# A change to a kernel

A Trainium2 kernel in Tile. Each change is traced through the code before it is run; then its result is given, and at the end why.

## The inputs

From the reference program:

~~~python
D_MODEL = 1024
BATCH = 1
SEQ = 256
DEPTH = 2
GRID_W = 64
CTX_LEN = 256
MLSTM_HEADS = 4
MLSTM_HEAD_DIM = D_MODEL // MLSTM_HEADS
D_MLSTM = MLSTM_HEADS * MLSTM_HEAD_DIM
MLSTM_CHUNK = 64
QK_CONV = 5
N_GATES = 2 * 2 * MLSTM_HEADS
FOURIER_GROUPS = 4
D_FOURIER = D_MODEL
FOURIER_GROUP_DIM = D_FOURIER // FOURIER_GROUPS
D_CONV = D_MODEL
DW_KERNEL = 31
D_FF = 2816
N_BRANCH = 3
D_BRANCH = D_MODEL
ALPHA = (2 * DEPTH) ** 0.25
BETA = (8 * DEPTH) ** -0.25
LN_EPS = 1e-5
IN_SIZES = (D_MLSTM, D_MLSTM, D_MLSTM, N_GATES, D_MLSTM, D_FOURIER, D_CONV, D_CONV, N_BRANCH * D_MODEL)
N_IN = sum(IN_SIZES)
N_QKVG = 3 * D_MLSTM + N_GATES
kernel_name = "hybrid_mlstm_fnet_conformer_prefix_dit"
_drawn_inputs = setup_inputs
def setup_inputs(seed: int = 0) -> dict:
    key = jax.random.key(seed)
    ks = jax.random.split(key, 24)
    nrm = lambda k, s: jax.random.normal(k, s, dtype=jnp.float32)
    i_bias = 0.1 * nrm(ks[10], (DEPTH, 2, 1, MLSTM_HEADS))
    f_bias = jnp.linspace(3.0, 6.0, MLSTM_HEADS, dtype=jnp.float32) + 0.1 * nrm(ks[11], (DEPTH, 2, 1, MLSTM_HEADS))
    return {
        "x": nrm(ks[0], (BATCH, SEQ, D_MODEL)),
        "c": nrm(ks[1], (BATCH, D_MODEL)),
        "ctx": nrm(ks[2], (BATCH, CTX_LEN, D_MODEL)),
        "c_ctx": nrm(ks[3], (D_MODEL,)),
        "w_ada": nrm(ks[4], (DEPTH, D_MODEL, 9 * D_MODEL)) * (0.5 * D_MODEL ** -0.5),
        "b_ada": 0.02 * nrm(ks[5], (DEPTH, 9 * D_MODEL)),
        "ln_g": 1.0 + 0.02 * nrm(ks[6], (DEPTH, 3, D_MODEL)),
        "ln_b": 0.02 * nrm(ks[7], (DEPTH, 3, D_MODEL)),
        "ffn_w1": nrm(ks[8], (DEPTH, 2, D_MODEL, D_FF)) * D_MODEL ** -0.5,
        "ffn_w3": nrm(ks[9], (DEPTH, 2, D_MODEL, D_FF)) * D_MODEL ** -0.5,
        "ffn_w2": nrm(ks[12], (DEPTH, 2, D_FF, D_MODEL)) * (D_FF ** -0.5 * BETA),
        "w_in": nrm(ks[13], (DEPTH, D_MODEL, N_IN)) * D_MODEL ** -0.5,
        "b_gates": jnp.concatenate([i_bias, f_bias], axis=2).reshape(DEPTH, N_GATES),
        "qk_conv_w": nrm(ks[14], (DEPTH, QK_CONV, 2 * D_MLSTM)) * QK_CONV ** -0.5,
        "mh_norm_g": 1.0 + 0.02 * nrm(ks[15], (DEPTH, D_MLSTM)),
        "dw_w": nrm(ks[16], (DEPTH, DW_KERNEL, D_CONV)) * DW_KERNEL ** -0.5,
        "dw_b": 0.02 * nrm(ks[17], (DEPTH, D_CONV)),
        "conv_norm_g": 1.0 + 0.02 * nrm(ks[18], (DEPTH, D_CONV)),
        "conv_norm_b": 0.02 * nrm(ks[19], (DEPTH, D_CONV)),
        "w_branch": nrm(ks[20], (DEPTH, N_BRANCH, D_BRANCH, D_MODEL)) * D_BRANCH ** -0.5,
        "w_out": nrm(ks[21], (DEPTH, D_MODEL, D_MODEL)) * (D_MODEL ** -0.5 * BETA),
    }
def setup_inputs(seed=0):
    import zlib
    import numpy as np
    out = dict(_drawn_inputs(seed))
    spreads = {}
    factors = {'ctx': 2.706,
     'c_ctx': 3.442,
     'b_ada': 5.534,
     'mh_norm_g': 49.999,
     'dw_b': 8.0,
     'conv_norm_g': 38.649,
     'conv_norm_b': 36.773}
    for name, (base, spread) in spreads.items():
        noise = np.random.default_rng([zlib.crc32(name.encode()), seed]).standard_normal(out[name].shape)
        drawn = base * np.exp(spread * noise) if base else spread * noise
        out[name] = jnp.asarray(drawn.astype(out[name].dtype))
    for name, factor in factors.items():
        out[name] = (out[name] * factor).astype(out[name].dtype)
    return out
~~~

## The kernel

This version passes the check below. Parts that the changes do not touch are left out, as marked.

~~~python
import math
from contextlib import ExitStack
import numpy as np
import concourse.bass as bass
from concourse import mybir
F32 = mybir.dt.float32
F32R = mybir.dt.float32r
AF = mybir.ActivationFunctionType
ALU = mybir.AluOpType
PSUM = bass.MemoryType.PSUM
L = 2
P = 128
D = 1024
KT = 8
TX = 256
NH = 4
DH = 256
FF = 2816
FT = 22
GROUPS = [range(0, 6), range(6, 14), range(14, 22)]
QKC = 5
DWC = 31
ALPHA = (2 * L) ** 0.25
EPS = 1e-5
GRID_W = 64
C_ADA = 0
C_LNG = 72
C_LNB = 96
C_QK = 120
C_MH = 200
C_DW = 208
C_DWB = 456
C_CNG = 464
C_CNB = 472
C_BG = 480
NPC = 481
T_Q, T_K, T_O, T_F, T_CV, T_CG, T_MG = 0, 8, 16, 24, 32, 40, 48
NST = 72
XR = slice(0, TX)
CR = slice(TX, 2 * TX)
def hybrid_kernel(tc, x, ctx, pos, cc, wada, pcol, w1, w3, w2a, w2b, wst, wv, wg, wbr, wout, dfc, dft, idn, lnrow, out):
    nc = tc.nc
    es = ExitStack()
    cst = es.enter_context(tc.tile_pool(name="cst", bufs=1))
    wp = es.enter_context(tc.tile_pool(name="wp", bufs=4))
    sp = es.enter_context(tc.tile_pool(name="sp", bufs=1))
    sm = es.enter_context(tc.tile_pool(name="sm", bufs=1))
    mmp = es.enter_context(tc.tile_pool(name="mmp", bufs=4, space=PSUM))
    atp = es.enter_context(tc.tile_pool(name="atp", bufs=4, space=PSUM))
    drp = es.enter_context(tc.tile_pool(name="drp", bufs=1, space=bass.MemoryType.DRAM))
    cnt = [0]
    def nm(s):
        cnt[0] += 1
        return f"{s}_{cnt[0]}"
    def slot(name, w=512, dt=F32):
        return sp.tile([P, 516], dt, tag="S", bufs=NS, name=nm(name))[:, :w]
    def pair(name, T):
        if T <= 256:
            t = slot(name, 512, F32R)
            return t[:, 0:T], t[:, 256:256 + T]
        return slot(name + "H", T, F32R), slot(name + "L", T, F32R)
    def aslot(name, w=512, dt=F32):
        return sp.tile([P, 516], dt, tag="A", bufs=NA, name=nm(name))[:, :w]
    def apair(name, T):
        if T <= 256:
            t = aslot(name, 512, F32R)
            return t[:, 0:T], t[:, 256:256 + T]
        return aslot(name + "H", T, F32R), aslot(name + "L", T, F32R)
    def own(name, bufs, w=512, full=512):
        return sp.tile([P, full], F32, tag=name, bufs=bufs, name=nm(name))[:, :w]
    def small(name, w, bufs=1):
        return sm.tile([P, w], F32, tag=name, bufs=bufs, name=nm(name))
    def bank(pool, name):
        return pool.tile([P, 512], F32, tag="ps", name=nm(name))
    act = nc.scalar.activation
    V = nc.vector
    PE = nc.tensor
    ident = cst.tile([P, P], F32, name="ident")
    nc.sync.dma_start(out=ident, in_=idn)
    sc = cst.tile([P, KT, 32], F32, name="sc")
    cct = cst.tile([P, KT, 2], F32, name="cct")
    nc.sync.dma_start(out=cct, in_=cc)
    pc = cst.tile([P, L, NPC], F32, name="pc")
    pw = aslot("pw", 272).rearrange("p (k c) -> p k c", k=4)
    onem = cst.tile([P, P], F32, name="onem")
    nc.gpsimd.memset(onem, 1.0 / D)
    ones = cst.tile([P, TX], F32, name="ones")
    nc.gpsimd.memset(ones, 1.0)
    mhalf = cst.tile([P, 8], F32, name="mhalf")
    nc.gpsimd.memset(mhalf, -0.5)
    nc.gpsimd.memset(sc, 0.0)
    act(sc[:, :, 0:2], cct, AF.Silu)
    pick = cst.tile([P, 2, 32], F32, name="pick")
    nc.gpsimd.memset(pick, 0.0)
    for s in range(2):
        nc.gpsimd.memset(pick[:, s, s:s + 1], 1.0)
    RT = cst.tile([P, 512], F32, name="RT")
    RM = cst.tile([P, 512], F32, name="RM")
    RMh = cst.tile([P, 512], F32R, name="RMh")
    RMl = cst.tile([P, 512], F32R, name="RMl")
    identr = cst.tile([P, P], F32R, name="identr")
    V.tensor_copy(identr, ident)
    me = cst.tile([P, 2], F32, name="me")
    nc.gpsimd.memset(RT, 0.0)
    nc.gpsimd.memset(RM, 0.0)
    nc.gpsimd.memset(me, 0.0)
    ada = [cst.tile([P, 9, 2, KT], F32, name=f"ada{l}") for l in range(L)]
    mod = [cst.tile([P, 3, 2, 2, KT], F32, name=f"mod{l}") for l in range(L)]
    lng = cst.tile([P, L, 2, 24], F32, name="lng")
    qkw = cst.tile([P, L, 80], F32, name="qkw")
    dww = cst.tile([P, L, 256], F32, name="dww")
    mhg = cst.tile([P, L, KT], F32, name="mhg")
    def col(l, c):
        return pc[:, l, c:c + 1]
    def prep_params():
        for l in range(L):
            V.tensor_scalar(lng[:, l, 0, :], pc[:, l, C_LNG:C_LNG + 24], ALPHA, None, op0=ALU.mult)
            V.tensor_scalar(lng[:, l, 1, :], pc[:, l, C_LNB:C_LNB + 24], ALPHA, None, op0=ALU.mult)
            V.tensor_copy(qkw[:, l, 0:40], pc[:, l, C_QK:C_QK + 40])
            V.tensor_scalar(qkw[:, l, 40:80], pc[:, l, C_QK + 40:C_QK + 80], DH ** -0.5, None, op0=ALU.mult)
            V.tensor_scalar(dww[:, l, 0:248], pc[:, l, C_DW:C_DW + 248], 0.5, None, op0=ALU.mult)
            V.tensor_scalar(mhg[:, l, :], pc[:, l, C_MH:C_MH + 8], 0.5, None, op0=ALU.mult)
    queue = []
    busy = [False]
    def bg(n):
        if busy[0]:
            return
        busy[0] = True
        while n > 0 and queue:
            try:
                next(queue[0])
                n -= 1
            except StopIteration:
                queue.pop(0)
        busy[0] = False
    def flush():
        while queue:
            bg(1)
    rate = [0.0]
    debt = [0.0]
    def tick():
        debt[0] += rate[0]
        n = int(debt[0])
        debt[0] -= n
        bg(n)
    def wchunk(src, w=1024):
        tick()
        with tc.high_priority(offset=PRE):
            raw = wp.tile([P, 1024], F32, tag="raw", bufs=NR, name=nm("raw"))[:, :w]
            nc.sync.dma_start(out=raw, in_=src)
            hi = wp.tile([P, 1024], F32R, tag="hi", bufs=NW, name=nm("whi"))[:, :w]
            lo = wp.tile([P, 1024], F32R, tag="lo", bufs=NW, name=nm("wlo"))[:, :w]
            act(hi, raw, AF.Copy)
            V.tensor_tensor(lo, raw, hi.bitcast(F32), op=ALU.subtract)
        return hi, lo
    def split_into(h, l, src):
        act(h, src, AF.Copy)
        V.tensor_tensor(l, src, h.bitcast(F32), op=ALU.subtract)
    def mm3(ps, W, X, ks, cs, first=True, last=True):
        n = len(ks)
        for i, kt in enumerate(ks):
            wh = W[0][:, i * P:(i + 1) * P]
            wl = W[1][:, i * P:(i + 1) * P]
            xh, xl = X[kt][0][:, cs], X[kt][1][:, cs]
            PE.matmul(ps, wh, xh, start=first and i == 0, stop=False)
            PE.matmul(ps, wh, xl, start=False, stop=False)
            PE.matmul(ps, wl, xh, start=False, stop=last and i == n - 1)
    def proj(tiles, X, nk, T, halves):
        parts = [XR, CR] if halves and T == 512 else [slice(0, T)]
        for r in parts:
            for ps, W, *x_only in tiles:
                if r == XR or not any(x_only):
                    mm3(ps[:, r], W, X, range(nk), r)
    def streams(T):
        return [(0, XR)] if T == TX else [(0, XR), (1, CR)]
    def ada_job(l, v):
        ss = range(1 if l == L - 1 and v > 4 else 2)
        for half in range(2):
            accs = [own("acc", 2) for _ in ss]
            for kt in range(0, KT, 2):
                raw = wp.tile([P, 1024], F32, tag="raw", bufs=NR, name=nm("araw"))
                nc.sync.dma_start(out=raw.rearrange("p (k c) -> p k c", k=2),
                                  in_=wada[l, kt * P:(kt + 2) * P, v * D + 512 * half:v * D + 512 * half + 512]
                                  .rearrange("(k p) c -> p k c", k=2))
                for k in range(2):
                    w = raw[:, 512 * k:512 * k + 512]
                    for s in ss:
                        c = sc[:, kt + k, s:s + 1]
                        if kt + k == 0:
                            V.tensor_scalar(accs[s], w, c, None, op0=ALU.mult)
                        else:
                            V.scalar_tensor_tensor(accs[s], w, c, accs[s], op0=ALU.mult, op1=ALU.add)
                yield
            ps = bank(atp, "adaps")
            for s in ss:
                for j in range(4):
                    PE.matmul(ps[32 * j:32 * j + 32, 0:P], pick[:, s, :], accs[s][:, j * P:(j + 1) * P],
                              start=s == 0, stop=s == ss[-1])
            rows = own("adar", 1, P, P)
            act(rows, ps[:, 0:P], AF.Copy)
            pt = bank(atp, "adat")
            PE.transpose(pt[:, 0:P], rows, ident)
            view = pt[:, 0:P].rearrange("p (j q) -> p j q", j=4)
# ... lines 204 to 208 left out
        if kind == 2 and sub != 1:
            V.tensor_scalar(ada[l][:, v, 0:len(ss), :], ada[l][:, v, 0:len(ss), :], 0.5, None, op0=ALU.mult)
        if kind == 1:
            for s in ss:
                sh, scl = ada[l][:, v - 1, s, :], ada[l][:, v, s, :]
                A, B = mod[l][:, sub, 0, s, :], mod[l][:, sub, 1, s, :]
                pl, ps_ = (l, sub - 1) if sub else (l - 1, 2)
                g = pc[:, pl, C_LNG + 8 * ps_:C_LNG + 8 * ps_ + 8]
                b = pc[:, pl, C_LNB + 8 * ps_:C_LNB + 8 * ps_ + 8]
# ... lines 218 to 223 left out
    def need(l, *vs):
        while any((l, v) not in ready_ada for v in vs):
            bg(1)
    def modcol(l, sub, which, s, dt):
        need(l, 3 * sub, 3 * sub + 1)
        return mod[l][:, sub, which, s, dt:dt + 1]
    def gatecol(l, sub, s, dt):
        need(l, 3 * sub + 2)
        return ada[l][:, 3 * sub + 2, s, dt:dt + 1]
    class Norm:
        def __init__(self):
            self.acc = {}
            self.rest = {0: [], 1: []}
        def add(self, s, y, late=False):
            if late:
                q = own("sq", 2, 256, 256)
# ... lines 240 to 251 left out
            V.tensor_tensor(a[:, 256:512], a[:, 256:512], q, op=ALU.add)
        def token_stats(self, s, pool=atp, center=None):
            ps = bank(pool, "lnps")
            for j in range(4):
# ... lines 256 to 270 left out
        def stats(self, s):
            rr = self.token_stats(s)
            pb = bank(atp, "lnb")
            for j in range(4):
                PE.matmul(pb[:, j * P:(j + 1) * P], rr[:, j:j + 1].to_broadcast([P, P]), ident, start=True, stop=True)
            bc = own("lnbc", 2)
            act(bc, pb, AF.Copy)
            return bc
    def norm_tile(bc, y):
        V.tensor_tensor(y, y, bc[:, 0:256], op=ALU.mult)
        V.tensor_tensor(y, y, bc[:, 256:512], op=ALU.add)
    def new_operand(T):
        return [pair("op", T) for _ in range(KT)]
    def modulate(src, U, dt, l, sub, s, r):
        u = own("u", 3, 256, 256)
        act(u, src, AF.Identity, scale=modcol(l, sub, 0, s, dt), bias=modcol(l, sub, 1, s, dt))
        split_into(U[dt][0][:, r], U[dt][1][:, r], u)
    def ln_close(bc, s, r, ys, nxt, U):
        for dt in range(KT):
            y = ys[dt][:, r]
            norm_tile(bc, y)
            modulate(y, U, dt, nxt[0], nxt[1], s, r)
    later = []
    def rescale(ys, l, j):
        for dt in range(KT):
            y = ys[dt]
            act(y, y, AF.Identity, scale=lng[:, l, 0, 8 * j + dt:8 * j + dt + 1],
                bias=lng[:, l, 1, 8 * j + dt:8 * j + dt + 1])
    def run_later():
        while later:
            later.pop(0)()
    class Output:
        def __init__(self):
            self.rows = []
            for n in range(4):
                t = aslot("lnrow")
                nc.sync.dma_start(out=t, in_=lnrow[:, n, :])
                self.rows.append(t)
            self.ps = [[bank(atp, "outps") for _ in range(2)] for _ in range(2)]
        def add(self, dt, y, g):
            c = dt % 4 * P
            yg = own("u", 3, 256, 256)
            act(yg, y, AF.Copy, scale=g)
            for tt in range(2):
                PE.transpose(self.ps[dt // 4][tt][:, c:c + P], yg[:, tt * P:(tt + 1) * P], ident)
        def finish(self, N):
            cent = {}
            def center(st):
                nm_ = small("nmean", 2)
                V.tensor_scalar(nm_, st[:, 0:2], -1.0, None, op0=ALU.mult)
                for hf in range(2):
                    for tt in range(2):
                        cent[hf, tt] = o = aslot("outs")
                        V.scalar_tensor_tensor(o, self.rows[hf], nm_[:, tt:tt + 1], self.ps[hf][tt],
                                               op0=ALU.mult, op1=ALU.add)
            rr = N.token_stats(0, mmp, center)
            for hf in range(2):
                for tt in range(2):
                    o = cent[hf, tt]
                    V.scalar_tensor_tensor(o, o, rr[:, tt:tt + 1], self.rows[2 + hf], op0=ALU.mult, op1=ALU.add)
                    nc.sync.dma_start(out=out[tt * P:(tt + 1) * P, hf * 512:hf * 512 + 512], in_=o)
    def residual(ps, ys, dt, l, sub, s, r, psr):
        V.scalar_tensor_tensor(ys[dt][:, r], ps[:, psr], gatecol(l, sub, s, dt), ys[dt][:, r],
                               op0=ALU.mult, op1=ALU.add)
    def closing(ys, l, sub, T, get_chunk, X, ks, nxt):
        N = Norm()
        O = Output() if nxt is None else None
        tail = TAIL if T == 512 else 0
        U = None
        for dt in range(KT - tail):
            ps = bank(mmp, "clo")
            mm3(ps[:, 0:T], get_chunk(dt), X, ks, slice(0, T))
            for s, r in streams(T):
                residual(ps, ys, dt, l, sub, s, r, r)
                N.add(s, ys[dt][:, r], T == TX and dt == KT - 1)
            if O and dt:
                O.add(dt - 1, ys[dt - 1], col(l, C_LNG + 8 * sub + dt - 1))
        bcs = {}
        if tail:
            W = {dt: get_chunk(dt) for dt in range(KT - tail, KT)}
            for s, r in streams(T):
                for dt in range(KT - tail, KT):
                    ps = bank(mmp, "clo")
                    mm3(ps[:, 0:256], W[dt], X, ks, r)
                    residual(ps, ys, dt, l, sub, s, r, slice(0, 256))
                    N.add(s, ys[dt][:, r], s == 0 and dt == KT - 1)
                bcs[s] = N.stats(s)
        if O:
            O.add(KT - 1, ys[KT - 1], col(l, C_LNG + 8 * sub + KT - 1))
            O.finish(N)
            return None
        U = new_operand(T)
        for s, r in streams(T):
            ln_close(bcs[s] if s in bcs else N.stats(s), s, r, ys, nxt, U)
        later.append(lambda y=ys: rescale(y, l, sub))
        return U
    def ffn(l, i, X, ys, T, nxt):
        sub = 2 * i
        G = {}
        def gated(fts, halves=False):
            tiles = []
            for ft in fts:
                for n, w in enumerate((w1, w3)):
                    W = ready[ft][n] if ft in ready else wchunk(w[l, i, ft])
                    tiles.append((bank(mmp, "ffps"), W))
                ready.pop(ft, None)
            proj(tiles, X, KT, T, halves)
            for n, ft in enumerate(fts):
                p1, p3 = tiles[2 * n][0], tiles[2 * n + 1][0]
                sg = aslot("sg", T)
                act(sg, p1[:, 0:T], AF.Silu)
                V.tensor_tensor(sg, p3[:, 0:T], sg, op=ALU.mult)
                G[ft] = pair("g", T) if T == TX else (aslot("gh", T, F32R), slot("gl", T, F32R))
                split_into(G[ft][0], G[ft][1], sg)
        gated([0, 1], not ready)
        run_later()
        for ft in range(2, 7):
            gated([ft])
        for gi, grp in enumerate(GROUPS):
            def chunk(dt):
                if gi == 0:
                    return wchunk(w2a[l, i, dt], 768)
                return wchunk(w2b[l, i, gi - 1, dt])
            if gi == 2:
                flush()
                U = closing(ys, l, sub, T, chunk, G, list(grp), nxt)
                break
            for dt in range(KT):
                ps = bank(mmp, "w2ps")
                mm3(ps[:, 0:T], chunk(dt), G, list(grp), slice(0, T))
                for s, r in streams(T):
                    residual(ps, ys, dt, l, sub, s, r, r)
            for ft in grp:
                del G[ft]
            for ft in range(grp[-1] + 2, min(grp[-1] + 10, FT)):
                gated([ft])
        return U
    def conv_taps(dst, src, wcols, n, T):
        dv = dst.rearrange("p (s t) -> p s t", t=TX)
        sv = src.rearrange("p (s t) -> p s t", t=TX)
        for j in range(n):
            o = j - n // 2
            if o == 0:
                continue
            a, b = max(0, -o), TX - max(0, o)
            V.scalar_tensor_tensor(dv[:, :, a:b], sv[:, :, a + o:b + o], wcols[:, j:j + 1], dv[:, :, a:b],
                                   op0=ALU.mult, op1=ALU.add)
            yield
    def mixer(l, X, ys, nxt):
        TQ = 512 if l == 0 else TX
        last = l == L - 1
        hs = drp.tile([KT, P, TQ], F32, name=f"hs{l}")
        cs = drp.tile([KT, P, TQ], F32, name=f"cs{l}")
        pg = bank(mmp, "gps")
        first = [(pg, wchunk(wg[l]))]
        early = {}
        for t in (T_K, T_K + 1, T_Q):
            early[t] = bank(atp, "qk")
            first.append((early[t], wchunk(wst[l, t]), t == T_Q and last))
        proj(first, X, KT, 512, True)
        (restore,) = later
        del later[:]
        for dt in range(KT):
            nc.sync.dma_start(out=hs[dt], in_=ys[dt][:, 0:TQ])
        gs = aslot("gs")
        act(gs, pg, AF.Identity, bias=col(l, C_BG))
        lf = aslot("lf")
        mn = aslot("mn")
        act(lf, gs, AF.Abs)
        act(lf, lf, AF.Exp, scale=-1.0)
        act(lf, lf, AF.Ln, bias=ones[:, 0:1])
        V.tensor_scalar(mn, gs, 0.0, None, op0=ALU.min)
        V.tensor_tensor(lf, mn, lf, op=ALU.subtract)
        RF = aslot("RF")
        for s, r in ((1, CR), (0, XR)):
            for d in range(2):
                q = 64 * d
                def rev(ap):
                    return ap[:, ::-1] if d else ap
# ... lines 450 to 460 left out
        for tt in range(4):
# ... lines 462 to 468 left out
        E = small("E", 8)
        idv = ident.rearrange("p (d q) -> p d q", d=2)[:, :, 0:4]
        V.tensor_scalar(E.rearrange("p (d h) -> p d h", d=2), idv, me[:, 1:2], None, op0=ALU.mult)
        pe = bank(atp, "pe")
        PE.matmul(pe[:, 0:8], ones[:, 0:P], E, start=True, stop=True)
        fend = small("fend", 8)
# ... lines 475 to 478 left out
        NC = Norm()
        def conv_job(dt):
# ... lines 481 to 495 left out
            for s, r in streams(TQ):
                NC.add(s, y[:, r])
            nc.sync.dma_start(out=cs[dt], in_=y)
            yield
        for dt in range(KT):
            queue.append(conv_job(dt))
        rate[0] = (RC1 if last else RC0) / 100
        Ha = [slot("ha", TQ) for _ in range(KT)]
        Vt = {}
        def qk_tile(t, tile, T):
            if t + tile in early:
                ps = early.pop(t + tile)
            else:
                ps = bank(mmp, "qk")
                proj([(ps, wchunk(wst[l, t + tile]))], X, KT, T, False)
            o = slot("qk", T)
            w = qkw[:, l, 5 * (t + tile):5 * (t + tile) + 5]
            act(o, ps[:, 0:T], AF.Identity, scale=w[:, 2:3])
            for _ in conv_taps(o, ps[:, 0:T], w, QKC, T):
                pass
            return o
        def v_pair(hp):
            Ws = [wchunk(wv[l, hp, c]) for c in range(4)]
            for t0 in (0, 2):
                pss = [bank(mmp, "v") for _ in range(2)]
                for kt in range(KT):
                    wh, wl = (w[:, (kt % 2) * 512:(kt % 2) * 512 + 512] for w in Ws[kt // 2])
                    for ps, tt in zip(pss, (t0, t0 + 1)):
                        xh, xl = (a[:, tt * P:(tt + 1) * P] for a in X[kt])
                        PE.matmul(ps, xh, wh, start=kt == 0, stop=False)
                        PE.matmul(ps, xh, wl, start=False, stop=False)
                        PE.matmul(ps, xl, wh, start=False, stop=kt == KT - 1)
                for ps, tt in zip(pss, (t0, t0 + 1)):
                    v = slot("v", 516)
                    vv = v.rearrange("p (h e) -> p h e", h=2)
                    act(vv[:, :, 0:256], ps.rearrange("p (h e) -> p h e", h=2), AF.Copy)
                    V.tensor_scalar(vv[:, :, 256:258], vv[:, :, 0:2], 1.0, 1.0, op0=ALU.min, op1=ALU.max)
                    Vt[2 * hp, tt] = v[:, 0:257]
                    Vt[2 * hp + 1, tt] = v[:, 258:515]
        lay = [[(0, 0, 256), (256, 128, 128)], [(0, 0, 128), (128, 0, 256)]]
        def weigh(h, s, qT, kT):
            c0 = TX * s
            def scores(k0):
                ps = bank(atp, "pS")
                for st in range(2):
                    for kt in range(2):
                        PE.matmul(ps[:, st * 256:(st + 1) * 256], kT[kt][:, k0 + st * P:k0 + (st + 1) * P],
                                  qT[kt][:, c0:c0 + 256], start=kt == 0, stop=kt == 1)
                return ps
            pS = scores(c0)
            pC = scores(TX) if s == 0 else None
            Pm, Pc = [], []
            for d in range(2):
                pb = bank(atp, "pb")
                one = identr[:, 64 * d + h:64 * d + h + 1].to_broadcast([P, P])
                PE.matmul(pb[:, 0:256], one, RMh[:, c0:c0 + 256], start=True, stop=False)
                PE.matmul(pb[:, 0:256], one, RMl[:, c0:c0 + 256], start=False, stop=True)
                if s == 0:
                    w = aslot("pc")
                    for st in range(2):
                        act(w[:, st * 256:(st + 1) * 256], pb[:, 0:256], AF.Exp, scale=-1.0,
                            bias=actx[:, st, d, h:h + 1])
                    V.tensor_tensor(w, pC, w, op=ALU.mult)
                    Pc.append(w)
                pm = aslot("pm", 384)
                for st, (c, t, n) in enumerate(lay[d]):
                    act(pm[:, c:c + n], pb[:, t:t + n], AF.Exp, scale=-1.0, bias=acol[:, 2 * s + st, d, h:h + 1])
                    dc = c + (st * P - t)
                    sgn = -1 if d else 1
                    nc.gpsimd.affine_select(pm[:, dc:dc + P], pm[:, dc:dc + P], pattern=[[sgn, P]],
                                            compare_op=ALU.is_ge, fill=0.0, base=0, channel_multiplier=-sgn)
                    V.tensor_tensor(pm[:, c:c + n], pS[:, st * 256 + t:st * 256 + t + n], pm[:, c:c + n], op=ALU.mult)
                Pm.append(pm)
            return Pm, Pc
        def values(h, s, Pm, Pc):
            hh = aslot("hh")
            for tt in range(2):
                ho = hh[:, tt * 256:(tt + 1) * 256]
                rc = small("rc", 2, 4)
                for d in range(2):
                    pn = bank(atp, "pn")
                    terms = []
                    for st, (c, t, n) in enumerate(lay[d]):
                        if t <= tt * P < t + n:
                            cc_ = c + tt * P - t
                            terms.append((Pm[d][:, cc_:cc_ + P], Vt[h, 2 * s + st]))
                    if s == 0:
                        for st in range(2):
                            terms.append((Pc[d][:, st * 256 + tt * P:st * 256 + (tt + 1) * P], Vt[h, 2 + st]))
                    for n, (a, b) in enumerate(terms):
                        PE.matmul(pn[:, 0:257], a, b, start=n == 0, stop=n == len(terms) - 1)
                    act(rc[:, d:d + 1], pn[:, 256:257], AF.Abs)
                    V.tensor_scalar(rc[:, d:d + 1], rc[:, d:d + 1], enm[:, 2 * s + tt, d, h:h + 1], None, op0=ALU.max)
                    V.reciprocal(rc[:, d:d + 1], rc[:, d:d + 1])
                    if d == 0:
# ... lines 591 to 599 left out
                nc.gpsimd.tensor_tensor(rs[:, 1:2], rs[:, 0:1], mhalf[:, 0:1], op=ALU.pow)
                V.tensor_scalar(ho, ho, mv[:, 0:1], rs[:, 1:2], op0=ALU.subtract, op1=ALU.mult)
            return hh
        def gated_heads(h, s, hh, so):
            c0 = TX * s
            pT = bank(atp, "pT")
            for vt in range(2):
                for tt in range(2):
                    PE.transpose(pT[:, vt * 256 + tt * P:vt * 256 + tt * P + P],
                                 hh[:, tt * 256 + vt * P:tt * 256 + vt * P + P], ident)
            for vt in range(2):
                V.tensor_tensor(Ha[2 * h + vt][:, c0:c0 + 256], pT[:, vt * 256:(vt + 1) * 256],
                                so[vt][:, c0:c0 + 256], op=ALU.mult)
        gates = {}
        def gate_ahead(b, dt):
            pm_ = bank(mmp, "mg")
            proj([(pm_, wchunk(wst[l, T_MG + 8 * b + dt]))], X, KT, TQ, False)
            gates[b, dt] = th = aslot("th", TQ)
            act(th, pm_[:, 0:TQ], AF.Tanh, scale=0.5)
        done = []
        kTs = {}
        def keys(h):
            if h < NH and h not in kTs:
                kTs[h] = [qk_tile(T_K, 2 * h + i, 512) for i in range(2)]
        for h in range(NH):
# ... lines 625 to 635 left out
            for i in range(2):
                dt = 2 * h + i
                ps = bank(mmp, "o")
                proj([(ps, wchunk(wst[l, T_O + dt]))], X, KT, TQ, False)
                o = slot("so", TQ)
                act(o, ps[:, 0:TQ], AF.Tanh, scale=0.5)
                act(o, o, AF.Identity, scale=mhg[:, l, dt:dt + 1], bias=mhg[:, l, dt:dt + 1])
                so.append(o)
            for n in order:
                done.append((h, n, values(h, n, *pw_.pop(n)), so))
        for dt in range(LA0):
            gate_ahead(0, dt)
        while done:
            gated_heads(*done.pop(0))
        merged = [None] * KT
        def branch(b, H, at=None, do=None):
            for dt in range(KT):
                if dt == at:
                    do()
                if (b, dt) not in gates:
                    gate_ahead(b, dt)
                th = gates.pop((b, dt))
                pb_ = bank(mmp, "br")
                proj([(pb_, wchunk(wbr[l, b, dt]))], H, KT, TQ, False)
                if b == 0:
                    merged[dt] = slot("mrg", TQ)
                    V.scalar_tensor_tensor(merged[dt], th, 1.0, pb_[:, 0:TQ], op0=ALU.add, op1=ALU.mult)
                else:
                    V.scalar_tensor_tensor(th, th, 1.0, pb_[:, 0:TQ], op0=ALU.add, op1=ALU.mult)
                    V.tensor_tensor(merged[dt], merged[dt], th, op=ALU.add)
        def operand_of(src):
            U = []
            for dt in range(KT):
                U.append(pair("op", TQ))
                split_into(U[dt][0], U[dt][1], src[dt])
            return U
        def table(src, w):
            raw = aslot("tabr", w)
            nc.sync.dma_start(out=raw, in_=src)
            t = (aslot("tabh", w, F32R), aslot("tabl", w, F32R))
            split_into(t[0], t[1], raw)
            return t
        chan = table(dfc, 512)
        time = [table(dft[:, k, :], 516) for k in range(2)]
        branch(0, operand_of(Ha))
        del Ha
        mid = small("mid", 16)
        midr = [sm.tile([P, 16], F32R, tag=t, bufs=1, name=nm(t)) for t in ("midh", "midl")]
        Hb = [None] * KT
        def groups(g):
            fT = []
            for i in range(2):
                ps = bank(mmp, "f")
                proj([(ps, wchunk(wst[l, T_F + 2 * g + i]))], X, KT, TQ, False)
                f = apair("f", TQ)
                split_into(f[0], f[1], ps[:, 0:TQ])
                fT.append(f)
            return fT
        def over_channels(g, s, fT):
            pq = []
            ps = bank(atp, "pq")
            for tt in range(2):
                o = ps[:, tt * 256:(tt + 1) * 256]
                for ct in range(2):
                    fh, fl = (a[:, s * TX + tt * P:s * TX + (tt + 1) * P] for a in fT[ct])
                    ch, cl = (a[:, ct * 256:(ct + 1) * 256] for a in chan)
                    PE.matmul(o, fh, ch, start=ct == 0, stop=False)
                    PE.matmul(o, fh, cl, start=False, stop=False)
                    PE.matmul(o, fl, ch, start=False, stop=ct == 1)
            for tt in range(2):
                o = ps[:, tt * 256:(tt + 1) * 256]
                t = aslot("pq", 512, F32R)
                hi, lo = t[:, 0:256], t[:, 256:512]
                V.tensor_copy(mid[:, (2 * s + tt) * 4 + g:(2 * s + tt) * 4 + g + 1], o[:, P:P + 1])
                act(hi[:, 0:P], o[:, 0:P], AF.Copy)
                act(hi[:, P:256], o[:, P:256], AF.Copy, scale=-1.0)
                V.tensor_tensor(lo[:, 0:P], o[:, 0:P], hi[:, 0:P].bitcast(F32), op=ALU.subtract)
                V.scalar_tensor_tensor(lo[:, P:256], o[:, P:256], -1.0, hi[:, P:256].bitcast(F32),
                                       op0=ALU.mult, op1=ALU.subtract)
                z = t.bitcast(F32).rearrange("p (a b) -> p a b", a=2)[:, :, P:P + 1]
                nc.gpsimd.memset(z, 0.0)
                pq.append((hi, lo))
            return pq
        def over_time(g, s, r, pq):
            ps = bank(atp, "hb")[:, 0:TX + 2]
            n = 0
            for tt in range(2):
                for part in range(2):
                    ph, pl = (a[:, part * P:(part + 1) * P] for a in pq[tt])
                    ch, cl = (a[:, part * 258:(part + 1) * 258] for a in time[tt])
                    PE.matmul(ps, ph, ch, start=n == 0, stop=False)
                    PE.matmul(ps, ph, cl, start=False, stop=False)
                    PE.matmul(ps, pl, ch, start=False, stop=n == 3)
                    n += 1
            fwd, bwd = ps[:, 0:TX], ps[:, 1:TX + 1][:, ::-1]
            split_into(Hb[g][0][:, r], Hb[g][1][:, r], fwd)
            split_into(Hb[4 + g][0][:, r], Hb[4 + g][1][:, r], bwd)
        fT = [groups(0)]
        for g in range(4):
            Hb[g] = pair("op", TQ)
            Hb[4 + g] = pair("op", TQ)
            pqs = [over_channels(g, s, fT[g]) for s, r in streams(TQ)]
            if g < 3:
                fT.append(groups(g + 1))
            for s, r in streams(TQ):
                over_time(g, s, r, pqs[s])
        n = 8 * len(streams(TQ))
        split_into(midr[0][:, 0:n], midr[1][:, 0:n], mid[:, 0:n])
        ps = bank(atp, "mid")[0:4]
        for s, r in streams(TQ):
            for tt in range(2):
                mh, ml = (m[:, (2 * s + tt) * 4:(2 * s + tt) * 4 + 4] for m in midr)
                ch, cl = (a[:, 0:TX] for a in time[tt])
                PE.matmul(ps[:, r], mh, ch, start=tt == 0, stop=False)
                PE.matmul(ps[:, r], mh, cl, start=False, stop=False)
                PE.matmul(ps[:, r], ml, ch, start=False, stop=tt == 1)
        rows = [a[0:4] for a in apair("mid", TQ)]
        split_into(rows[0], rows[1], ps[:, 0:TQ])
        for g in range(4):
            for part in range(2):
                nc.sync.dma_start(out=Hb[4 + g][part][0:1, :].bitcast(F32),
                                  in_=rows[part][g:g + 1, :].bitcast(F32))
        Hc = []
        def conv_norm():
# ... lines 760 to 762 left out
            for dt in range(KT):
                y = aslot("cn", TQ)
                nc.sync.dma_start(out=y, in_=cs[dt])
                for s, r in streams(TQ):
                    norm_tile(bcs[s], y[:, r])
                act(y, y, AF.Silu, scale=col(l, C_CNG + dt), bias=col(l, C_CNB + dt))
                hc = pair("op", TQ)
                split_into(hc[0], hc[1], y)
                Hc.append(hc)
        branch(1, Hb, CNAT, conv_norm)
        del Hb
        for dt in range(LA2):
            gate_ahead(2, dt)
        branch(2, Hc)
        del Hc
        M = []
        ys = []
        for dt in range(KT):
            m = pair("op", TQ)
            act(m[0], merged[dt], AF.Copy, scale=0.5)
            V.scalar_tensor_tensor(m[1], merged[dt], 0.5, m[0].bitcast(F32), op0=ALU.mult, op1=ALU.subtract)
            M.append(m)
            merged[dt] = None
            y = slot("y", TQ)
            nc.sync.dma_start(out=y, in_=hs[dt])
            ys.append(y)
        restore(ys)
        U = closing(ys, l, 1, TQ, lambda dt: wchunk(wout[l, dt]), M, range(KT), nxt)
        return U, ys
    U = new_operand(512)
    ys = [slot("y") for _ in range(KT)]
    ready = {}
    for part in range(4):
        ps = bank(atp, "adaps")
        dts = range(2 * part, 2 * part + 2)
        k2 = slice(2 * part, 2 * part + 2)
        for kt in range(0, KT, 2):
            raw = wp.tile([P, 1024], F32, tag="raw", bufs=NR, name=nm("araw"))
            for k in range(2):
                nc.sync.dma_start(out=raw[:, 512 * k:512 * k + 512].rearrange("p (v c) -> p v c", v=2),
                                  in_=wada[0, (kt + k) * P:(kt + k + 1) * P, 0:2 * D]
                                  .rearrange("k (v c) -> k v c", v=2)[:, :, 256 * part:256 * part + 256])
            for k in range(2):
                for j in range(4):
                    PE.matmul(ps[32 * j:32 * j + 32, 0:P], sc[:, kt + k, :],
                              raw[:, 512 * k + P * j:512 * k + P * j + P],
                              start=kt + k == 0, stop=kt + k == KT - 1)
            if part == 0 and kt == 0:
                nc.sync.dma_start(out=pw, in_=pos)
                nc.sync.dma_start(out=pc, in_=pcol)
            if kt % 4 == 2:
                dt = 2 * part + kt // 4
                nc.sync.dma_start(out=ys[dt][:, XR], in_=x[:, dt, :])
                nc.sync.dma_start(out=ys[dt][:, CR], in_=ctx[:, dt, :])
                yv = ys[dt][:, XR].rearrange("p (r c) -> p r c", c=GRID_W)
                pv = pw[:, dt, 0:4].unsqueeze(2) if dt < 4 else pw[:, dt - 4, 4:4 + GRID_W].unsqueeze(1)
                V.tensor_tensor(yv, yv, pv.to_broadcast([P, 4, GRID_W]), op=ALU.add)
        rows = own("adar", 1, P, P)
        act(rows, ps[:, 0:P], AF.Copy)
        pt = bank(atp, "adat")
        PE.transpose(pt[:, 0:P], rows, ident)
        view = pt[:, 0:P].rearrange("p (v hf q) -> p v hf q", v=2, hf=2)
        for v in range(2):
            bias = pc[:, 0, C_ADA + 8 * v + 2 * part:C_ADA + 8 * v + 2 * part + 2]
            for s in range(2):
                V.tensor_tensor(ada[0][:, v, s, k2], view[:, v, :, s], bias, op=ALU.add)
        for s in range(2):
            V.tensor_scalar(mod[0][:, 0, 0, s, k2], ada[0][:, 1, s, k2], 1.0, None, op0=ALU.add)
            V.tensor_copy(mod[0][:, 0, 1, s, k2], ada[0][:, 0, s, k2])
        for dt in dts:
            for s, r in streams(512):
                modulate(ys[dt][:, r], U, dt, 0, 0, s, r)
        ready.setdefault(part // 2, []).append(wchunk((w1, w3)[part % 2][0, 0, part // 2]))
    for dt in range(KT):
        act(ys[dt], ys[dt], AF.Copy, scale=ALPHA)
    prep_params()
    jobs = [(0, v) for v in range(2, 9)] + [(1, v) for v in range(9)]
    def background(n, r):
        queue.extend(ada_job(*j) for j in jobs[:n])
        del jobs[:n]
        rate[0] = r / 100
    background(J0, RA0)
    U = ffn(0, 0, U, ys, 512, (0, 1))
    rate[0] = 0.0
    U, ys = mixer(0, U, ys, (0, 2))
    background(J1, RA1)
    U = ffn(0, 1, U, ys, 512, (1, 0))
    background(len(jobs), RA2)
    U = ffn(1, 0, U, ys, 512, (1, 1))
    rate[0] = 0.0
    U, ys = mixer(1, U, ys, (1, 2))
    ffn(1, 1, U, ys, TX, None)
    es.close()
NS = 40
NA = 14
NR = 4
NW = 5
PRE = 140
TAIL = 4
J0 = 7
J1 = 4
RA0 = 135
RA1 = 75
RA2 = 75
RC0 = 240
RC1 = 255
LA0 = 2
LA2 = 2
CNAT = 6
def _tiles(w, cols):
    *lead, K, M = w.shape
    n = len(lead)
    a = w.reshape(*lead, K // P, P, M // cols, cols)
    a = a.transpose(*range(n), n + 2, n + 1, n, n + 3)
    return np.ascontiguousarray(a).reshape(*lead, M // cols, P, K // P * cols)
def _cols(a):
    *lead, K = a.shape
    a = a.reshape(*lead, K // P, P)
    return np.moveaxis(a, -1, 0)
def _sincos(rows, cols, d):
    quarter = d // 4
    f = np.float32
    omega = f(1.0) / (f(10000.0) ** (np.arange(quarter, dtype=f) / f(quarter)))
    r = np.arange(rows, dtype=f)[:, None] * omega
    c = np.arange(cols, dtype=f)[:, None] * omega
    re = np.concatenate([np.sin(r), np.cos(r)], axis=-1)
    ce = np.concatenate([np.sin(c), np.cos(c)], axis=-1)
    return np.concatenate([re.T.reshape(4, P, rows), ce.T.reshape(4, P, cols)], axis=2).transpose(1, 0, 2).astype(f)
def _feature_major(a):
    return np.ascontiguousarray(a.T.reshape(KT, P, -1).transpose(1, 0, 2))
def layout(i):
# ... lines 894 to 896 left out
    a["ctx"] = _feature_major(i["ctx"][0])
    a["pos"] = _sincos(TX // GRID_W, GRID_W, D)
    a["cc"] = np.ascontiguousarray(np.stack([_cols(i["c"][0]), _cols(i["c_ctx"])], axis=-1))
    a["wada"] = np.ascontiguousarray(i["w_ada"])
# ... lines 901 to 943 left out
NAMES = ["x", "ctx", "pos", "cc", "wada", "pcol", "w1", "w3", "w2a", "w2b", "wst", "wv", "wg", "wbr", "wout", "dfc",
         "dft", "idn", "lnrow"]
def kernel(**inputs):
# ... lines 947 to 952 left out
    for k in NAMES:
        v = arrays[f"in_{k}_dram"]
        aps.append(nc.dram_tensor(f"in_{k}_dram", v.shape, mybir.dt.from_np(v.dtype), kind="ExternalInput").ap())
    o = nc.dram_tensor("out_0_dram", (TX, D), F32, kind="ExternalOutput").ap()
# ... lines 957 to 961 left out
~~~

## The check

Each version is built for the chip and then run in the instruction-level simulator with its race detector on. The run must end, and the outputs must be finite and agree with the reference within bounds. A version can fail by a data race, a semaphore race, a deadlock, NaN or inf, wrong values, a read of memory that it has not written, or a refusal by the build. The simulator fills memory that was never written with NaN and refuses most reads of bytes that still belong to an earlier tile. Tile gives a tile its slot at its first write; tiles of one tag take their slots in the order in which the code first writes them, while other ready work may be reordered; a deadlock over slots is found when the kernel is built. The race detector takes semaphore waits and drains, with what follows from them, as order. Queue order serves between TensorE's matmuls and transposes, except in the row-tile case below; on another engine it does not order a compute instruction's write after an earlier compute instruction's read, whatever the distance. It also counts as data races, when nothing orders them, two engines on one PSUM bank and 32-partition quadrant, reads included; two matmuls from different row tiles of one tiling mode into one bank and quadrant; and two Pool instructions in which different Q7 cores both read or both write the same 16 partitions, the cores being counted from each operand's start partition. A wait on an engine's compute instruction covers its earlier compute instructions. Most reads of SBUF or PSUM bytes last written under another tensor's name are refused, padding included.

## Change 1, to the kernel above

~~~diff
--- before.py
+++ after.py
@@ -53,14 +53,16 @@
         cnt[0] += 1
         return f"{s}_{cnt[0]}"
     def slot(name, w=512, dt=F32):
-        return sp.tile([P, 516], dt, tag="S", bufs=NS, name=nm(name))[:, :w]
+        return sp.tile([P, 512], dt, tag="S", bufs=NS, name=nm(name))[:, :w]
+    def vslot(name, w=516, dt=F32):
+        return sp.tile([P, 516], dt, tag="V", bufs=8, name=nm(name))[:, :w]
     def pair(name, T):
         if T <= 256:
             t = slot(name, 512, F32R)
             return t[:, 0:T], t[:, 256:256 + T]
         return slot(name + "H", T, F32R), slot(name + "L", T, F32R)
     def aslot(name, w=512, dt=F32):
-        return sp.tile([P, 516], dt, tag="A", bufs=NA, name=nm(name))[:, :w]
+        return sp.tile([P, 512], dt, tag="A", bufs=NA, name=nm(name))[:, :w]
     def apair(name, T):
         if T <= 256:
             t = aslot(name, 512, F32R)
@@ -75,6 +77,7 @@
     act = nc.scalar.activation
     V = nc.vector
     PE = nc.tensor
+    sp.tile([P, 48], F32, tag="pad", bufs=1, name="pad")
     ident = cst.tile([P, P], F32, name="ident")
     nc.sync.dma_start(out=ident, in_=idn)
     sc = cst.tile([P, KT, 32], F32, name="sc")
@@ -380,7 +383,7 @@
                 sg = aslot("sg", T)
                 act(sg, p1[:, 0:T], AF.Silu)
                 V.tensor_tensor(sg, p3[:, 0:T], sg, op=ALU.mult)
-                G[ft] = pair("g", T) if T == TX else (aslot("gh", T, F32R), slot("gl", T, F32R))
+                G[ft] = pair("g", T) if T == TX else (aslot("gh", T, F32R), (vslot if ft % 2 else slot)("gl", T, F32R))
                 split_into(G[ft][0], G[ft][1], sg)
         gated([0, 1], not ready)
         run_later()
@@ -526,7 +529,7 @@
                         PE.matmul(ps, xh, wl, start=False, stop=False)
                         PE.matmul(ps, xl, wh, start=False, stop=kt == KT - 1)
                 for ps, tt in zip(pss, (t0, t0 + 1)):
-                    v = slot("v", 516)
+                    v = vslot("v")
                     vv = v.rearrange("p (h e) -> p h e", h=2)
                     act(vv[:, :, 0:256], ps.rearrange("p (h e) -> p h e", h=2), AF.Copy)
                     V.tensor_scalar(vv[:, :, 256:258], vv[:, :, 0:2], 1.0, 1.0, op0=ALU.min, op1=ALU.max)
@@ -670,9 +673,10 @@
                 split_into(U[dt][0], U[dt][1], src[dt])
             return U
         def table(src, w):
-            raw = aslot("tabr", w)
+            new = vslot if w > 512 else aslot
+            raw = new("tabr", w)
             nc.sync.dma_start(out=raw, in_=src)
-            t = (aslot("tabh", w, F32R), aslot("tabl", w, F32R))
+            t = (new("tabh", w, F32R), new("tabl", w, F32R))
             split_into(t[0], t[1], raw)
             return t
         chan = table(dfc, 512)
@@ -853,7 +857,7 @@
     U, ys = mixer(1, U, ys, (1, 2))
     ffn(1, 1, U, ys, TX, None)
     es.close()
-NS = 40
+NS = 32
 NA = 14
 NR = 4
 NW = 5
~~~

### Trace

1. Hunks in order.
- `slot` and `aslot` shrink from [P, 516] to [P, 512] (tags S and A). A new `vslot` has tag V with 8 slots of [P, 516].
- A `pad` tile of 48 fp32 columns is requested from `sp`.
- In `ffn`, with T = 512, the low half of odd `ft` moves from S to V.
- `v_pair` writes its value tiles to V.
- `table` uses V when `w > 512`, otherwise A, for the raw, high and low tiles.
- `NS` goes from 40 to 32. `NA` stays 14.

2. Do the narrower tiles cut any access off? Users of `slot` ask for 512, TQ, T or 256 columns. The 516-wide users printed before the change were `slot("v", 516)` and `table(dft[:, k, :], 516)`. Both now reach `vslot`. `pw` asks for 272 columns and its last index is `4:4 + GRID_W`, inside 68 columns per k. `lnrow` and `outs` use 512. In `values`, reads go to `v[:, 0:257]` and `v[:, 258:515]`, inside 516. The printed accesses fit.

3. Space. Before: 54 tiles of 2064 bytes, each padded to 2080 (a multiple of 32), 112320 bytes per partition. After: 46 × 2048 + 8 × 2080 + 192 = 94208 + 16640 + 192 = 111040 bytes. The total shrinks even if `pad` is given bytes. `pad` is never written or read, so no access depends on it.

4. V tag in `ffn` at T = 512. `gated([0, 1])` and then `gated` for 2 to 6 give odd 1, 3, 5: three V tiles. After group 0 is consumed, `range(7, 15)` adds odd 7, 9, 11, 13: four live. After group 1, `range(15, 22)` adds 15, 17, 19, 21: four live. Eight slots cover this. The writers are `split_into(G[ft][0], G[ft][1], sg)`, and the full T columns are written before any `mm3` reads them.

5. V tag in the mixer. `v_pair` makes 4 tiles per head pair, so two pairs make 8, exactly the slot count. Columns 0:256 and 256:258 of each half are written, 516 in all, before the matmul reads of 257. The tables come after the heads: each of the two `time` tables needs raw, high and low, so 6 V tiles. The value tiles have by then had their last readers, which precede in code. No V shortage appears.

6. A tag. `gh` has at most 9 live plus `sg`, as before. The time tables have left A, so A pressure in the mixer falls. Nothing suspicious here.

7. S tag in `ffn` at T = 512. The operand X comes from `new_operand(512)`: `pair` returns two slots for each of 8 entries, 16 slots. `ys` takes 8. Even `gl` tiles: the live set 6..14 contains 6, 8, 10, 12, 14, so 5. The sum is 29 of 32. In `closing`, X has had its last read at `gated([21])`. The new U takes 16, `ys` 8 and even `gl` 4: 28 of 32. The first ffn therefore fits.

8. S tag in the mixer, l = 0, TQ = 512, heads phase. X holds 16, and `ys` is released after `restore` is taken out of `later` and the tiles are stored to `hs`. `Ha` grows to 8, which leaves 8 for q, k and `so` tiles. Before the change the same 8 were left, since the eight value tiles sat in S: 40 − 16 − 8 − 8 = 8. Some of the loop lines that order these are left out, but the budget is unchanged.

9. S tag after the heads. Can `operand_of(Ha)` still be placed? The V slots that the `time` tables leave free are idle here, but S can no longer use them. Is X still needed? `branch` calls `gate_ahead` with X for dt 2..7 of b = 0, `groups(g)` projects T_F from X, and branches 1 and 2 gate from X. So 16 slots stay held. `Ha` holds 8, 24 in all, leaving 8 free.
- dt = 0: `U.append(pair("op", TQ))` and `split_into(U[dt][0], U[dt][1], src[dt])` take 2 slots; `Ha[0]` is then released. Free: 7.
- dt = 3: free before is 5, after is 4.
- dt = 6: free before is 2, after is 1.
- dt = 7: free before is 1. The high half takes it. The low half is first written by `V.tensor_tensor(l, src, h.bitcast(F32), op=ALU.subtract)`, whose source is `Ha[7]`. The holders are X 16, U 15 and `Ha[7]` 1: 32. A 33rd slot is needed.

10. Could another tile give up a slot first? `Ha[7]` is released only after that same subtraction reads it. The U tiles are released only after the `proj` of dt = 7 in `branch(0, ...)`, and even the first output tile multiplies `X[kt][1]` for kt = 7, which is the unwritten low half. X is released only after `gate_ahead(2, 7)`. Reordering ready work does not reach it: its `th` tile follows in tag A the `f` and `pq` tiles and the `th` tiles that wait on branch 0 products, and the four `mmp` banks are held likewise. Every holder depends on the blocked write, so the wait is a cycle.

11. An independent second place is `merged[dt] = slot("mrg", TQ)` in branch 0. X 16 and H 16 already fill 32 while `mrg` 0 wants a slot. H cannot be released before the eighth `proj`. With `br` banks held by the unwritten `mrg` tiles, only four `mmp` banks exist, so the eighth projection cannot start. The old count was 16 + 16 + 8 = 40, or 39 if the last tile reuses an H slot, which fits 40 and not 32. This confirms step 9 without relying on its one-slot margin.

12. Remaining places. Branch 1 repeats the shortage: X 16, `Hb` 16 and `merged` 8 make 40. In the second mixer, TQ = 256 gives one slot per pair for `Hb` and U, so those peaks are X 16 + 8 + 8 = 32, but the first mixer is met earlier. The vector, scalar and PE operands keep their memories and dtypes: `vslot` is SBUF with F32R where `F32R` is passed. No new engine pairing on a bank is introduced.

13. Weighing. Space, shapes, written bytes and the V tag all close. The S tag does not: at l = 0 the kernel needs 33 slots in `operand_of` and up to 40 in branch 0, against `NS = 32`, on every schedule. The left-out lines (`conv_job` among them) could only add S holders. The forecast is a deadlock over S slots, reported when the kernel is built.

Verdict before the run: it deadlocks (chance of passing: 3 in 100).

### Result

The version deadlocked.

~~~text
DeadlockException: Deadlock detected!
Tile opL_1037_6276 (needed by I-6278, InstTensorTensor from kernel.py::161) is waiting for a slot of tag 'S' of pool 'sp' (bufs=32); all of that tag's slots are held by ha_632_3928, opH_1022_6247, opH_1024_6251, opH_1026_6255, opH_1028_6259, opH_1030_6263, opH_1032_6267, opH_1034_6271, opH_1036_6275, opH_566_3529, opH_568_3531, opH_570_3533, opH_572_3535, opH_574_3537, opH_576_3539, opH_578_3541, opH_580_3543, opL_1023_6248, opL_1025_6252, opL_1027_6256, opL_1029_6260, opL_1031_6264, opL_1033_6268, opL_1035_6272, opL_567_3530, opL_569_3532, opL_571_3534, opL_573_3536, opL_575_3538, opL_577_354 [cut]
Tile whi_1077_6549 (needed by I-6551, InstActivation from kernel.py::156) is waiting for a slot of tag 'hi' of pool 'wp' (bufs=5); all of that tag's slots are held by whi_1040_6288, whi_1045_6325, whi_1055_6401, whi_1067_6484, whi_1073_6518.
Tile raw_1096_6695 (needed by I-6696, InstDMACopy from kernel.py::153) is waiting for a slot of tag 'raw' of pool 'wp' (bufs=4); all of that tag's slots are held by raw_1076_6547, raw_1079_6577, raw_1086_6619, raw_1091_6658.
Tile cv_1071_6515 (needed by I-6522, InstMatmult from kernel.py::168) is waiting for a slot of tag 'ps' of pool 'mmp' (bufs=4); all of that tag's slots are held by br_1038_6279, br_1043_6318, br_1053_6394, br_1063_6468.
If the tiles on a line above must be live at the same time, raise bufs= for their tag or give some of them another tag.
  line 961, in kernel: with TileContext(nc) as tc:
~~~

## Trying a fix

Step 9 found this: the first line's `opL_1037` is `U[7]`'s low half, waiting in tag 'S' (bufs=32) beside `ha_632`; that holder list is cut. Step 11 adds `mrg`. The repair must lend tag V to both, so `NS = 32` stays and the `table` line leaves V.

~~~diff
--- before.py
+++ after.py
@@ -63,5 +63,5 @@
         return slot(name + "H", T, F32R), slot(name + "L", T, F32R)
     def aslot(name, w=512, dt=F32):
-        return sp.tile([P, 512], dt, tag="A", bufs=NA, name=nm(name))[:, :w]
+        return sp.tile([P, 516], dt, tag="A", bufs=NA, name=nm(name))[:, :w]
     def apair(name, T):
         if T <= 256:
@@ -662,5 +662,5 @@
                 proj([(pb_, wchunk(wbr[l, b, dt]))], H, KT, TQ, False)
                 if b == 0:
-                    merged[dt] = slot("mrg", TQ)
+                    merged[dt] = vslot("mrg", TQ)
                     V.scalar_tensor_tensor(merged[dt], th, 1.0, pb_[:, 0:TQ], op0=ALU.add, op1=ALU.mult)
                 else:
@@ -670,12 +670,14 @@
             U = []
             for dt in range(KT):
-                U.append(pair("op", TQ))
+                if dt == KT - 1 and TQ > TX:
+                    U.append((slot("opH", TQ, F32R), vslot("opL", TQ, F32R)))
+                else:
+                    U.append(pair("op", TQ))
                 split_into(U[dt][0], U[dt][1], src[dt])
             return U
         def table(src, w):
-            new = vslot if w > 512 else aslot
-            raw = new("tabr", w)
+            raw = aslot("tabr", w)
             nc.sync.dma_start(out=raw, in_=src)
-            t = (new("tabh", w, F32R), new("tabl", w, F32R))
+            t = (aslot("tabh", w, F32R), aslot("tabl", w, F32R))
             split_into(t[0], t[1], raw)
             return t
~~~

S peaks at exactly 32: X 16, U 15 and `Ha[7]`, later X 16 with `Hb` 16. V holds the low half and seven `mrg` tiles; `merged[7]` reuses the low half's slot after the eighth projection. With A 516 wide again the space is 65536 + 45760 + 192 = 111488 bytes, below 112320. The risk is the zero margin in S should left-out conversion or `conv_job` lines take S tiles; a pass is expected. Chance of passing: 86 in 100.

The patched version passed the check.

The run confirms that the three hunks together remove the build deadlock; none was tested alone, and the patched version was not run on a chip. It cures the fault. "The repair must lend tag V to both" is too strong: a 33rd S slot would also place the low half, for 2048 bytes more, if the partition has them; that version was not built. Given up are the narrow A tiles and the tables in V. In the first mixer's `closing`, some of the new operand's tiles wait for `M`.

## Why change 1 failed

The rule comes from the message: a tile waits until a slot of its tag is free, and Tile stops the build when every holder depends on the blocked write. Before the change `NS = 40` protected these lines, since tag S then covered the peak of 33 in `operand_of` and the 39 or 40 of branch 0.

On a chip. The build stops while the instructions are being ordered, so no program exists and nothing reaches a chip.

The trace in hindsight. The forecast was right. Step 9 decided it, naming the 33rd slot, its holders and the subtraction. The recount agrees: 111040 bytes in step 3, 29 and 28 slots in step 7, 8 free slots in step 8.

The result bears out step 10 on reordering: four `br` tiles hold all of `mmp`. Step 8 rested partly on left-out loop lines.

The second shortage, in step 11, was not reached by the message. The patched version lacks it, and step 12's 40 in branch 1, because `merged` lives in V.

To carry over. When a change cuts `bufs` of a shared tag and moves some tiles to another tag, recount the live tiles of both tags in every phase that uses them, not only where the moved tiles lived. In a loop that allocates two tiles and frees one, count the last trip before its final read releases the source.
